# A change to a kernel

A Trainium2 kernel in raw Bass. Each change is traced through the code before it is run; then its result is given, and at the end why.

## The inputs

From the reference program:

~~~python
D_MODEL = 2048
BATCH = 1
SEQ = 256
DEPTH = 2
MEM_LEN = 256
HEAD_DIM = 128
RET_HEADS = 4
RET_WIDTH = RET_HEADS * HEAD_DIM
RET_CHUNK = 128
MLA_HEADS = 4
MLA_NOPE = 128
MLA_ROPE = 64
MLA_V = 128
MLA_Q_RANK = 384
MLA_KV_RANK = 128
MLA_WIDTH = MLA_HEADS * MLA_V
ATTN_BLOCK = 128
MLSTM_HEADS = 4
MLSTM_WIDTH = MLSTM_HEADS * HEAD_DIM
MLSTM_CHUNK = 128
CONV_WIDTH = 4
MEM_HEADS = 4
MEM_WIDTH = MEM_HEADS * HEAD_DIM
MIX_WIDTH = RET_WIDTH + MLA_WIDTH + MLSTM_WIDTH + MEM_WIDTH
ROPE_THETA = 10000.0
LN_EPS = 1e-5
RMS_EPS = 1e-6
DEEPNORM_ALPHA = (2 * DEPTH) ** 0.25
DEEPNORM_BETA = (8 * DEPTH) ** -0.25
IN_SPLITS = (RET_WIDTH, RET_WIDTH, RET_WIDTH,
             MLA_Q_RANK, MLA_KV_RANK, MLA_ROPE,
             MLSTM_WIDTH, MLSTM_WIDTH, MLSTM_WIDTH,
             MLSTM_HEADS, MLSTM_HEADS,
             MEM_WIDTH,
             MIX_WIDTH)
IN_WIDTH = sum(IN_SPLITS)
kernel_name = "hymba_ret_mla_mlstm_deepnorm"
_drawn_inputs = setup_inputs
def setup_inputs(seed: int = 0) -> dict:
    key = jax.random.key(seed)
    ks = jax.random.split(key, 24)
    f32 = jnp.float32
    def nrm(k, shape, std):
        return jax.random.normal(k, shape, f32) * std
    def gain(k, shape):
        return 1.0 + 0.02 * jax.random.normal(k, shape, f32)
    L = DEPTH
    return {
        "x": nrm(ks[0], (BATCH, SEQ, D_MODEL), 1.0),
        "mem": nrm(ks[1], (BATCH, MEM_LEN, D_MODEL), 1.0),
        "positions": jnp.tile(jnp.arange(SEQ, dtype=jnp.int32)[None, :], (BATCH, 1)),
        "w_in": nrm(ks[2], (L, D_MODEL, IN_WIDTH), D_MODEL ** -0.5),
        "ret_norm_g": gain(ks[3], (L, RET_WIDTH)),
        "mla_q_norm_g": gain(ks[4], (L, MLA_Q_RANK)),
        "mla_w_uq": nrm(ks[5], (L, MLA_Q_RANK, MLA_HEADS * (MLA_NOPE + MLA_ROPE)), MLA_Q_RANK ** -0.5),
        "mla_kv_norm_g": gain(ks[6], (L, MLA_KV_RANK)),
        "mla_w_ukv": nrm(ks[7], (L, MLA_KV_RANK, MLA_HEADS * (MLA_NOPE + MLA_V)), MLA_KV_RANK ** -0.5),
        "ml_conv_w": nrm(ks[8], (L, CONV_WIDTH, MLSTM_WIDTH), CONV_WIDTH ** -0.5),
        "ml_conv_b": nrm(ks[9], (L, MLSTM_WIDTH), 0.02),
        "ml_w_q": nrm(ks[10], (L, MLSTM_HEADS, HEAD_DIM, HEAD_DIM), HEAD_DIM ** -0.5),
        "ml_w_k": nrm(ks[11], (L, MLSTM_HEADS, HEAD_DIM, HEAD_DIM), HEAD_DIM ** -0.5),
        "ml_i_bias": nrm(ks[12], (L, MLSTM_HEADS), 0.1),
        "ml_f_bias": jnp.linspace(3.0, 6.0, MLSTM_HEADS, dtype=f32)[None, :] + nrm(ks[13], (L, MLSTM_HEADS), 0.1),
        "ml_skip": gain(ks[14], (L, MLSTM_WIDTH)),
        "ml_norm_g": gain(ks[15], (L, MLSTM_WIDTH)),
        "w_mem_kv": nrm(ks[16], (L, D_MODEL, 2 * MEM_WIDTH), D_MODEL ** -0.5),
        "w_out": nrm(ks[17], (L, MIX_WIDTH, D_MODEL), DEEPNORM_BETA * MIX_WIDTH ** -0.5),
        "ln_g": gain(ks[18], (L, D_MODEL)),
        "ln_b": nrm(ks[19], (L, D_MODEL), 0.02),
    }
def setup_inputs(seed=0):
    import zlib
    import numpy as np
    out = dict(_drawn_inputs(seed))
    spreads = {}
    factors = {'mem': 3.695,
     'ret_norm_g': 8.0,
     'mla_q_norm_g': 8.0,
     'mla_kv_norm_g': 8.0,
     'ml_conv_b': 8.0,
     'ml_i_bias': 64.0,
     'ml_skip': 23.343,
     'ml_norm_g': 8.0,
     'w_mem_kv': 3.553}
    for name, (base, spread) in spreads.items():
        noise = np.random.default_rng([zlib.crc32(name.encode()), seed]).standard_normal(out[name].shape)
        drawn = base * np.exp(spread * noise) if base else spread * noise
        out[name] = __import__('jax').numpy.asarray(drawn.astype(out[name].dtype))
    for name, factor in factors.items():
        out[name] = (out[name] * factor).astype(out[name].dtype)
    return out
~~~

## The kernel

This version passes the check below. Parts that the changes do not touch are left out, as marked.

~~~python
from contextlib import ExitStack
import numpy as np
import concourse.bass as bass
from concourse import mybir
F32 = mybir.dt.float32
F32R = mybir.dt.float32r
I32 = mybir.dt.int32
ALU = mybir.AluOpType
ACT = mybir.ActivationFunctionType
AX = mybir.AxisListType
P = 128
DEPTH = 2
D_MODEL = 2048
SEQ = 256
MEM_LEN = 256
HEADS = 4
HD = 128
NOPE, ROT = 128, 64
QRANK, KVRANK = 384, 128
TAPS = 4
NT = SEQ // P
KT = D_MODEL // P
# ... lines 23 to 26 left out
ALPHA = (2 * DEPTH) ** 0.25
# ... lines 28 to 33 left out
_names = ("rq", "rk", "rv", "aq", "akv", "ape", "lx", "lv", "lo", "li", "lf", "cq", "z")
# ... lines 35 to 42 left out
CHUNKS = [("memv", W, "tok"), *_halves("memk", "lx", "cq"),
          ("akv", AKV_W, "tok"), ("aq", QRANK - QHEAD, "tok"), ("lv", W, "tok"), ("lo", W, "tok"),
# ... lines 45 to 47 left out
NCH = len(CHUNKS)
CI = {c[0]: i for i, c in enumerate(CHUNKS)}
# ... lines 50 to 53 left out
SPAN = [KT // 2 if layout == "feat" else KT for _, _, layout in CHUNKS]
WIDTH = [2 * w if layout == "feat" else w for _, w, layout in CHUNKS]
SLOT_AT = np.concatenate([[0], np.cumsum(SPAN)]).tolist()
PLACE = [(c, k) for c in range(NCH) for k in range(SPAN[c])]
SLOTS = len(PLACE)
PAIRS = SLOTS // 2
RAW = 4
RING = 5
AHEAD = 4
CHUNK_AT = np.concatenate([[0], np.cumsum([n * P * w for n, w in zip(SPAN, WIDTH)])]).tolist()
C_RETG, C_CG, C_CONVW, C_CONVB, C_SKIP, C_MLG, C_IB, C_FB = 0, 4, 8, 24, 28, 32, 36, 37
C_LNG, C_LNB = 38, 38 + KT
NCOLS = 38 + 2 * KT
# ... lines 67 to 70 left out
FR, FM = HD // 2, ROT // 2
PE_AT = {}
FIRST_PE, FIRST_ACT, FIRST_DVE = {}, {}, {}
LATER_PE, LATER_ACT, LATER_DVE = {}, {}, {}
def _put(table, slot, *step):
    table.setdefault(slot, []).append(step)
# ... lines 77 to 89 stand in the diff
        (119, "ml_out", 0), (121, "ml_out", 1), (127, "ml_out", 2), (129, "ml_out", 3),
        (131, "mla_qr", 0), (132, "mla_qr", 1), (133, "mla_kn", 0), (135, "mla_kn", 1),
        (136, "mla_qn", 0), (138, "mla_qn", 1), (140, "mla_v", 0), (142, "mla_v", 1), (143, "qrT", 0),
        (150, "cellT", 0), (151, "cellT", 1),
# ... lines 94 to 97 left out
    _put(PE_AT, _s, *_step)
NBANK = 4
ACT_AT = {}
for _j in range(8):
    _put(LATER_ACT, 8 + 3 * _j // 2, "normalise", _j)
# ... lines 103 to 112 stand in the diff
for _s, *_step in [
        (28, "part", "memk", 0), (36, "part", "memk", 1), (44, "part", "lx", 0), (52, "part", "lx", 1),
        (60, "part", "cq", 0), (68, "part", "cq", 1),
        (188, "part", "z3_", 0), (196, "part", "z3_", 1), (204, "part", "z2_", 0), (212, "part", "z2_", 1),
# ... lines 117 to 123 stand in the diff
        (138, "mla_kn", 0), (140, "mla_kn", 1), (141, "mla_qn", 0), (143, "mla_qn", 1),
        (145, "mla_v", 0), (147, "mla_v", 1), (149, "qrT", 0),
        (160, "rqT", 0), (161, "rqT", 1), (176, "rkT", 0), (178, "rkT", 1),
        (180, "rv", 0), (181, "rv", 1),
# ... lines 128 to 131 left out
    _put(ACT_AT, _s, *_step)
DVE_AT = {}
for _j in range(8):
    _put(LATER_DVE, 21 + 2 * _j, "x_lo", _j)
# ... lines 136 to 148 stand in the diff
for _s, *_step in [
        (20, "memv", 0), (22, "memv", 1),
        (29, "joined", "memk", 0), (37, "joined", "memk", 1), (45, "joined", "lx", 0), (53, "joined", "lx", 1),
        (61, "joined", "cq", 0), (69, "joined", "cq", 1),
# ... lines 153 to 155 left out
        (123, "lo", "wukv", 0), (125, "lo", "wukv", 1), (128, "lo", "ckvT", 0),
        (31, "lo", "memk", 0), (39, "lo", "memk", 1), (63, "lo", "cq", 0), (71, "lo", "cq", 1),
# ... lines 158 to 176 left out
    _put(DVE_AT, _s, *_step)
HI_STEPS = [step for slot in sorted(ACT_AT) for step in ACT_AT[slot] if step[0] in ("memk", "cq", "mem_pT", "wukv", "ckvT")]
for _c in range(NOUT - 1):
    if _c < NOUT - 2:
        _put(DVE_AT, SLOT_AT[OUT0 + _c + 1] + 4, "residual", _c)
    else:
        _put(FIRST_DVE, SLOT_AT[OUT0 + _c + 1] + 4, "residual", _c)
        _put(LATER_DVE, SLOT_AT[OUT0 + _c + 1] + 4 + 6, "residual", _c, 0)
        _put(LATER_DVE, SLOT_AT[OUT0 + _c + 1] + 4 + 9, "residual", _c, 1)
def _both(own, every):
    return {t: own.get(t, []) + every.get(t, []) for t in {*own, *every}}
PE_STEPS = [_both(own, PE_AT) for own in (FIRST_PE, LATER_PE)]
ACT_STEPS = [_both(own, ACT_AT) for own in (FIRST_ACT, LATER_ACT)]
# ... lines 190 to 196 stand in the diff
FINAL = [(i, n) for i in range(NT) for n in range(0, D_MODEL, FINAL_WIDTH[i])]
def pair_at(m):
    c, k = PLACE[2 * m]
    w = WIDTH[c]
    return CHUNK_AT[c] + k * P * w, w
def two_pi_parts():
    first = 6.28125
    second = 253.0 / 2 ** 17
    return first, second, 2.0 * np.pi - first - second
PI_IN = 3.1415925
class Signal:
    def __init__(self, sem, per_layer, before=0, step=1):
        self.sem, self.per_layer, self.before, self.step = sem, per_layer, before, step
    def at(self, layer, i):
        return layer * (self.per_layer * self.step) + (self.before + i + 1) * self.step
def build_trunk(nc, a, out):
    ctx = ExitStack()
    with ctx:
        def sb(name, shape, dt=F32):
            return ctx.enter_context(nc.sbuf_tensor(name, shape, dt))
        def signal(name, per_layer, before=0, step=1):
            return Signal(ctx.enter_context(nc.semaphore(name)), per_layer, before, step)
        X = sb("X", [P, NT, D_MODEL])
        xx = sb("xx", [P, KT, 2, SEQ], F32R)
# ... lines 221 to 223 left out
        mm = sb("mm", [P, KT, 2, MEM_LEN], F32R)
        mh, ml = mm[:, :, 0, :], mm[:, :, 1, :]
        with nc.sbuf_tensor("Yr", [P, 1024], F32R) as Yr:
            pass
        Y = sb("Y", [P, KT * SEQ])
        raw = sb("raw", [P, RAW, 2 * 512])
        hi, lo = sb("hi", [P, RING, 512], F32R), sb("lo", [P, RING, 512], F32R)
# ... lines 231 to 234 left out
        for i in range(10):
            size = {0: NT * HEADS * (HD + 1), 3: 4 * (SEQ + PAD)}.get(i, 4 * SEQ)
            with nc.sbuf_tensor(f"B{i}r", [P, 4 * SEQ], F32R) as same_place:
# ... lines 238 to 240 left out
        qrT = sb("qrT", [P, 2, SEQ])
        krr = sb("krr", [P, NT, P])
        krT = sb("krT", [P, 2, SEQ])
# ... lines 244 to 264 left out
        memT = [B[i][:, 0:4 * SEQ] for i in range(4)]
# ... lines 266 to 274 left out
        LX = B[3][:, 0:4 * (SEQ + PAD)].rearrange("p (j t) -> p j t", j=4)
# ... lines 276 to 281 left out
        row = [B[6][0:HEADS, r * SEQ:(r + 1) * SEQ] for r in range(4)]
# ... lines 283 to 292 left out
        ckvp = pTl[:, 0, 0:SEQ], pTl[:, 0, SEQ:2 * SEQ]
# ... lines 294 to 297 left out
        yT = Y[:, :].rearrange("p (k t) -> p k t", k=KT)
        junk = tmp
        early = [Br[i][:, :].rearrange("p (a k t) -> p a k t", a=2, k=2) for i in (1, 2, 3, 0)]
        def y_part(part, j):
            if j < len(early):
                return early[j][:, part, :, :]
            return (xh, xl)[part][:, OUT_ORDER[2 * j]:OUT_ORDER[2 * j] + 2, :]
        ident = ident_buf[:, :]
        decay = const[:, K_DECAY:K_DECAY + HEADS * TRI].rearrange("p (h c) -> p h c", h=HEADS)
        tri, big = const[:, K_TRI:K_TRI + TRI], const[:, K_BIG:K_BIG + TRI]
# ... lines 308 to 313 stand in the diff
        acc_read = [signal(f"acc_read{p}", 0, before=2) for p in range(2)]
        joined, lo_part = signal("joined", 14), signal("lo_part", 14)
        kq_split = signal("kq_split", 4)
        silu_done = signal("silu_done", 8)
        job_done = signal("job_done", 0)
        bank_read = [signal(f"bank_read{b}", 0, before=1) for b in range(NBANK)]
# ... lines 320 to 326 stand in the diff
        ready = signal("ready", 0)
        cols_in = signal("cols_in", 1, step=16)
        lw_in = signal("lw_in", 1, step=16)
        mlaw_in = signal("mlaw_in", 2, step=16)
        gb0_in, gb_in = signal("gb0_in", 0, step=16), signal("gb_in", 0, step=16)
# ... lines 332 to 342 left out
        mrow_out, mrow_in = signal("mrow_out", 1, step=16), signal("mrow_in", 1, step=16)
# ... lines 344 to 358 left out
        stored = signal("stored", 0, step=16)
        dve_own, act_own = signal("dve_own", 0), signal("act_own", 0)
        def stand_alone(eng):
            eng.sem_inc(alone.sem, 1)
        def stays(l, t):
            return l == DEPTH - 1 and t >= SLOT_AT[LAST]
        def place(l, t, ring):
            if stays(l, t):
                return (ml if ring is hi else mh)[:, t - SLOT_AT[LAST], 0:WIDTH[LAST]]
            return ring[:, t % RING, 0:WIDTH[PLACE[t][0]]]
        def A_out3(b):
            return acc[:, acc_turn(DEPTH - 1, LAST - 1)[1], b, :]
# ... lines 371 to 375 left out
        def wait_job(eng, l, *jobs):
            eng.wait_ge(job_done.sem, job_done.at(0, max(JOB[(l, *job)] for job in jobs)))
        def wait_read(eng, l, *jobs):
            last = {}
            for job in jobs:
                b, u = bank_of(l, job)
                last[b] = max(u, last.get(b, 0))
            for b, u in last.items():
# ... lines 384 to 389 stand in the diff
            return divmod(l * NCH + c, 2)
        def wait_acc_free(eng, l, c):
            n, p = acc_turn(l, c)
            eng.wait_ge(acc_read[p].sem, acc_read[p].at(0, 2 * n - 1))
        def wait_acc_read(eng, l, c, halves=2):
            n, p = acc_turn(l, c)
            eng.wait_ge(acc_read[p].sem, acc_read[p].at(0, 2 * n + halves - 1))
        def acc_sem(l, name):
            return acc_read[acc_turn(l, CI[name])[1]].sem
        def A(l, name, i):
            return acc[:, acc_turn(l, CI[name])[1], i, :]
        JOINED = [("memk", 0), ("memk", 1), ("lx", 0), ("lx", 1), ("cq", 0), ("cq", 1),
                  *((f"z{g}_", q) for g in (3, 2, 1, 0) for q in range(2))]
        def wait_joined(eng, l, name, q):
            eng.wait_ge(joined.sem, joined.at(l, JOINED.index((name, q))))
        def sums(name, q):
            if name == "lx":
                return LX[:, 2 * q:2 * q + 2, PAD:PAD + SEQ]
# ... lines 408 to 410 left out
        def operand(l, name, i):
# ... lines 412 to 420 left out
                return bank(l, (name, i)), pTh[:, i % 2, :], pTl[:, i % 2, :], free_bank(l, name, i)
            return A(l, "memv", i), mV[0][:, i, :], mV[1][:, i, :], acc_sem(l, "memv")
        block = ctx.enter_context(nc.Block())
        def load_x(eng, cb):
# ... lines 425 to 454 stand in the diff
                    if l == 0 and m in (5, 6, 7, 8):
                        q = m - 5
                        sp.dma_start(Y[:, q * 1024:(q + 1) * 1024], a["x_t"][:, q * 1024:(q + 1) * 1024])\
                          .then_inc(xT_in[q].sem, 16)
                    if l == 0 and m == 9:
                        sp.dma_start(pos[:, :], a["pos"]).then_inc(rotary_in.sem, 16)
                        sp.dma_start(freq[:, :], a["freq"]).then_inc(rotary_in.sem, 16)
                    if l == 0 and m == 14:
                        sp.dma_start(ident, a["ident"]).then_inc(ident_in.sem, 16)
                    if l == 0 and m == 16:
                        sp.dma_start(const[:, :], a["const"]).then_inc(const_in.sem, 16)
                    if l == 0 and m in (64, 68, 72, 76):
                        load_x(sp, (m - 64) // 4)
                    if m == 20:
                        sp.dma_start(B[6][:, 0:1024], a["lw"][l:l + 1, :].rearrange("o (p n) -> p (o n)", p=P))\
                          .then_inc(lw_in.sem, 16)
                    if m == 24:
                        if l == 0:
                            sp.wait_ge(x_lo.sem, x_lo.at(0, 7))
                        else:
                            sp.wait_ge(y_lo.sem, y_lo.at(l - 1, 7))
                        sp.dma_start(Y[:, 0:1024], a["wukv"][l:l + 1, :].rearrange("o (p n) -> p (o n)", p=P))\
                          .then_inc(mlaw_in.sem, 16)
                        sp.dma_start(Y[:, 1024:3328], a["wuq"][l:l + 1, :].rearrange("o (p n) -> p (o n)", p=P))\
                          .then_inc(mlaw_in.sem, 16)
                    if l == 1 and m == 32:
                        wait_chunk(sp, l, CI["memk1"])
                        sp.dma_start(gb0_place[:, :], a["gb"][0:1, :].partition_broadcast(P).rearrange("p o n -> p (o n)"))\
                          .then_inc(gb0_in.sem, 16)
                    if m == 54:
                        sp.wait_ge(scan_done.sem, scan_done.at(l, 0))
                        sp.dma_start(a["mrow"], row[1]).then_inc(mrow_out.sem, 16)
                    if m == 57:
                        sp.wait_ge(mrow_out.sem, mrow_out.at(l, 0))
                        wait_job(sp, l, ("mem_out", 1))
                        sp.dma_start(B[9][:, 0:1024], a["mrow"].rearrange("h t -> (h t)").partition_broadcast(P))\
                          .then_inc(mrow_in.sem, 16)
                    if l == DEPTH - 1 and m == 136:
                        sp.wait_ge(y_lo.sem, y_lo.at(l, 7))
                        sp.dma_start(Y[:, :], a["gb"][l:l + 1, :].partition_broadcast(P)
                                     .rearrange("p o n -> p (o n)")).then_inc(gb_in.sem, 16)
            for b, (i, n) in enumerate(FINAL):
                if i == 0:
                    sp.wait_ge(finished.sem, b + 1)
                elif b < 2 + BY_MATMUL:
                    sp.wait_ge(copied.sem, b - 2 + 1)
                else:
                    sp.wait_ge(finished.sem, b - BY_MATMUL + 1)
                sp.dma_start(out[i * P:(i + 1) * P, n:n + FINAL_WIDTH[i]], X[:, i, n:n + FINAL_WIDTH[i]])\
                  .then_inc(stored.sem, 16)
            sp.wait_ge(stored.sem, len(FINAL) * 16)
        @block.gpsimd
        def _(pool):
            pool.wait_ge(ready.sem, 1)
            def root(dst, src, n):
                return pool.tensor_tensor(dst, src, half[:, 0:n], ALU.pow)
            for l in range(DEPTH):
# ... lines 512 to 519 left out
                if l == DEPTH - 1:
# ... lines 521 to 524 left out
                pool.wait_ge(ln_var.sem, ln_var.at(l, 0))
                root(ln_rstd[:, :], ln_stats[:, :, 0, 0], NT).then_inc(ln_pow.sem, 1)
                pool.wait_ge(ln_mean.sem, ln_mean.at(l, 0))
                pool.wait_ge(ln_pow.sem, ln_pow.at(l, 0))
# ... lines 529 to 534 stand in the diff
            def link(ins):
# ... lines 536 to 545 stand in the diff
                    cb, i = divmod(b, 2)
                    blk = X[:, i, cb * 512:(cb + 1) * 512]
                    if b == 0:
                        act.wait_ge(ln_done.sem, ln_done.at(l, -1))
                    act.activation(blk, blk, ACT.Identity, scale=ln_rstd[:, i:i + 1], bias=ln_shift[:, i:i + 1])\
                       .then_inc(normed.sem, 1)
                def rotary(_):
# ... lines 553 to 556 left out
                def x_hi_(j):
                    if l == 0:
                        act.wait_ge(xT_in[j // 2].sem, 16)
                        act.activation(xh[:, 2 * j:2 * j + 2, :], xT0[:, j, :].rearrange("p (k t) -> p k t", k=2),
                                       ACT.Copy).then_inc(x_hi.sem, 1)
# ... lines 562 to 568 left out
                def y_hi_(j):
# ... lines 570 to 575 left out
                    act.activation(y_part(0, j), yT[:, k:k + 2, :], ACT.Copy).then_inc(y_hi.sem, 1)
                def hi_of(name):
                    def go(i):
                        if name == "mem_pT":
                            wait_job(act, l, (name, i), *([("mem_out", 0)] if i >= 2 else []))
                        elif name == "wukv":
                            act.wait_ge(mlaw_in.sem, mlaw_in.at(l, 1))
                            wait_job(act, l, ("mem_out", 1))
                        elif name == "ckvT":
# ... lines 585 to 587 left out
                        src, part, _, _ = operand(l, name, i)
                        act.activation(part, src, ACT.Copy).then_inc(hi_part.sem, 1)
                    return go
                def part_(name, q):
# ... lines 592 to 599 left out
                    act.activation(sums(name, q), acc[:, acc_turn(l, c)[1], :, SEQ:2 * SEQ], ACT.Copy)\
                       .then_inc(lo_part.sem, 1)
                def mem_exp(h):
# ... lines 603 to 609 left out
                    e.then_inc(free_bank(l, "mem_scores", h), 1)
# ... lines 611 to 645 left out
                def pair(name, dst):
                    def evacuate(i):
                        wait_job(act, l, (name, i))
                        act.activation(dst[:, 2 * i:2 * i + 2, :], bank(l, (name, i)).rearrange("p (j t) -> p j t", j=2),
                                       ACT.Copy).then_inc(free_bank(l, name, i), 1)
                    return evacuate
                def ml_fold(_):
                    wait_job(act, l, ("ml_fold", 0))
                    act.wait_ge(conv_done.sem, conv_done.at(l, 0))
                    act.activation(qk[:, :, :], bank(l, ("ml_fold", 0)).rearrange("p (h d) -> p h d", h=HEADS), ACT.Copy)\
                       .then_inc(free_bank(l, "ml_fold", 0), 1)
                def softplus(_):
# ... lines 658 to 660 left out
                def gate_floor(_):
# ... lines 662 to 666 left out
                def lv(i):
                    wait_chunk(act, l, CI["lv"])
                    act.wait_ge(ones_done.sem, ones_done.at(l, 0))
                    act.activation(lv1[:, i, :, 0:HD], A(l, "lv", i).rearrange("p (h e) -> p h e", h=HEADS), ACT.Copy)\
                       .then_inc(acc_sem(l, "lv"), 1)
                def lo_(i):
                    wait_chunk(act, l, CI["lo"])
                    act.activation(sigo[:, i, :], A(l, "lo", i), ACT.Sigmoid).then_inc(acc_sem(l, "lo"), 1)
                def rv_(i):
                    wait_chunk(act, l, CI["rv"])
                    act.activation(rv[:, i, :], A(l, "rv", i), ACT.Copy).then_inc(acc_sem(l, "rv"), 1)
                def kpeT(_):
                    wait_job(act, l, ("kpeT", 0))
                    for r in range(2):
                        half_ = slice(r * ROT, (r + 1) * ROT)
                        m = act.activation(krT[half_, r, :], bank(l, ("kpeT", 0))[half_, 0:SEQ], ACT.Copy)
                    m.then_inc(free_bank(l, "kpeT", 0), 1)
                def mla_v(i):
                    wait_job(act, l, ("mla_v", 1))
                    act.activation(mlaV[:, i, :], bank(l, ("mla_v", i)), ACT.Copy).then_inc(free_bank(l, "mla_v", i), 1)
                def qrT_(_):
                    wait_job(act, l, ("qrT", 0))
                    act.activation(qrT[:, :, :], bank(l, ("qrT", 0)).rearrange("p (j t) -> p j t", j=2), ACT.Copy)\
                       .then_inc(free_bank(l, "qrT", 0), 1)
                def turned(name, dst):
                    def evacuate(i):
                        wait_job(act, l, (name, i))
                        act.activation(dst[:, :, i * P:(i + 1) * P], bank(l, (name, i)).rearrange("p (h t) -> p h t", h=HEADS),
                                       ACT.Copy).then_inc(free_bank(l, name, i), 1)
                    return evacuate
                def silu(g, i):
                    wait_joined(act, l, f"z{g}_", i)
                    act.activation(sums(f"z{g}_", i), sums(f"z{g}_", i), ACT.Silu).then_inc(silu_done.sem, 1)
                steps = {"m_hi": m_hi, "normalise": normalise, "rotary": rotary, "x_hi": x_hi_, "y_hi": y_hi_, "memk": hi_of("memk"), "wukv": hi_of("wukv"), "ckvT": hi_of("ckvT"),
                         "cq": hi_of("cq"), "part": part_, "mem_exp": mem_exp, "mem_pT": hi_of("mem_pT"),
                         "mla_exp": mla_exp, "mla_pT": mla_pT, "silu_conv": silu_conv, "akv": akv, "aq": aq,
                         "ml_q": pair("ml_q", lqT), "ml_fold": ml_fold, "softplus": softplus,
                         "gate_floor": gate_floor, "ml_decay": ml_decay, "lv": lv, "lo": lo_, "rv": rv_,
                         "kpeT": kpeT, "mla_kn": pair("mla_kn", knT), "mla_qn": pair("mla_qn", qnT),
# ... lines 706 to 719 stand in the diff
            l = DEPTH - 1
            act.wait_ge(ln_pow.sem, ln_pow.at(l, 1))
            act.activation(tmp[:, 0:P], ident, ACT.Copy, scale=ln_rstd[:, 1:2]).then_inc(diag_done.sem, 1)
            for b in range(BY_MATMUL):
                act.wait_ge(scaled.sem, b + 1)
                act.activation(X[:, 1, b * 512:(b + 1) * 512], A_out3(b), ACT.Copy).then_inc(copied.sem, 1)
        @block.tensor
        def _(pe):
            pe.sem_inc(tile_used.sem, RING)
            pe.wait_ge(ready.sem, 1)
            for _ in range(2):
                pe.matmul(work[:, NBANK - 1, :], tmp[:, 0:P], tmp[:, :], start=True, stop=True)
            for l in range(DEPTH):
# ... lines 733 to 737 left out
                def turn(dst, src):
                    return pe.transpose(dst, src, ident[0:src.shape[0], 0:src.shape[0]])
                def product(o, a_, b_, start=True, stop=True):
                    (ah, al), (bh, bl) = a_, b_
                    pe.matmul(o, ah, bh, start=start, stop=False)
                    pe.matmul(o, al, bh, start=False, stop=False)
                    return pe.matmul(o, ah, bl, start=False, stop=stop)
# ... lines 745 to 755 left out
                def mem_scores(h):
                    if h == 0:
                        pe.wait_ge(kq_split.sem, kq_split.at(l, 3))
                    o = take("mem_scores", h)
# ... lines 760 to 772 left out
                def mem_out(q):
                    wait_acc_read(pe, l, CI["memv"])
# ... lines 775 to 783 left out
                def ml_fold(_):
# ... lines 785 to 789 left out
                def ml_q(q):
                    if q == 0:
                        wait_read(pe, l, ("ml_fold", 0))
# ... lines 793 to 832 left out
                def ml_scores(h):
                    if h == 0:
                        wait_read(pe, l, ("ml_q", 0), ("ml_q", 1))
# ... lines 836 to 904 left out
                def mla_out(q):
# ... lines 906 to 908 left out
                    for h in (2 * q, 2 * q + 1):
                        c = (h % 2) * 256
                        pe.matmul(o[:, c:c + 256], mlaV[:, 0, h * HD:(h + 1) * HD], probT[:, h % 2, 0:256],
                                  start=True, stop=False, skip_group_check=True)
                        m = pe.matmul(o[:, c + P:c + 256], mlaV[:, 1, h * HD:(h + 1) * HD], probT[:, h % 2, 256:TRI],
                                      start=False, stop=True, skip_group_check=True)
                    m.then_inc(job_done.sem, 1)
                def turn_heads(name, src):
                    def turned(i):
                        pe.wait_ge(roped.sem, roped.at(l, i + (2 if name == "rkT" else 0)))
                        o = take(name, i)
                        for h in range(HEADS):
                            m = turn(o[:, h * P:(h + 1) * P], src[:, i, h * HD:(h + 1) * HD])
# ... lines 922 to 928 left out
                def ret_out(q):
# ... lines 930 to 932 left out
                    for h in (2 * q, 2 * q + 1):
                        pt, c, v = probT[:, h % 2, :], (h % 2) * 256, slice(h * HD, (h + 1) * HD)
# ... lines 935 to 946 left out
                steps = {"xT": xT, "mem_scores": mem_scores, "mem_pT": mem_pT, "mem_out": mem_out,
                         "ml_fold": ml_fold, "ml_q": ml_q, "gateT": gateT,
# ... lines 949 to 954 left out
                for t in range(SLOTS if l < DEPTH - 1 else SLOT_AT[LAST]):
                    c, k = PLACE[t]
# ... lines 957 to 959 left out
                    if c < OUT0:
                        ah, al = both_parts[:, k, 0, :], both_parts[:, k, 1, :]
                    else:
# ... lines 963 to 970 stand in the diff
                        pe.wait_ge(y_lo.sem, y_lo.at(l, k // 2))
                    pe.wait_ge(hi_done.sem, hi_done.at(l, t))
# ... lines 973 to 984 stand in the diff
                            for j in range(2):
                                q = slice(kk * FEAT + j * P, kk * FEAT + (j + 1) * P)
                                pe.matmul(acc[:, p, j, :], hi[:, s, q], x, start=k == 0 and kk == 0, stop=False,
                                          skip_group_check=True)
                        pe.wait_ge(lo_done.sem, lo_done.at(l, t))
                        for kk in range(2):
                            for j in range(2):
                                q = slice(kk * FEAT + j * P, kk * FEAT + (j + 1) * P)
                                m = pe.matmul(acc[:, p, j, 0:SEQ], lo[:, s, q], both_parts[:, 2 * k + kk, 0, :], start=False,
                                              stop=2 * k + kk == KT - 1, skip_group_check=True)
                    m.then_inc(tile_used.sem, 1)
                    for step, *args in PE_STEPS[l].get(t, ()):
                        steps[step](*args)
            l, w = DEPTH - 1, CHUNKS[LAST][1]
            p = acc_turn(l, LAST)[1]
            wait_acc_free(pe, l, LAST)
            for i in range(NT):
                o, q = acc[:, p, i, 0:w], slice(i * P, (i + 1) * P)
                for k in range(KT):
                    t = SLOT_AT[LAST] + k
                    ah, al = y_part(0, k // 2)[:, k % 2, q], y_part(1, k // 2)[:, k % 2, q]
                    if i == 0:
                        pe.wait_ge(hi_done.sem, hi_done.at(l, t))
                    pe.matmul(o, ah, place(l, t, hi), start=k == 0, stop=False)
                    pe.matmul(o, al, place(l, t, hi), start=False, stop=False)
                    if i == 0:
                        pe.wait_ge(lo_done.sem, lo_done.at(l, t))
                    m = pe.matmul(o, ah, place(l, t, lo), start=False, stop=k == KT - 1)
                m.then_inc(first_rows.sem if i == 0 else tile_used.sem, 1 if i == 0 else KT)
            wait_acc_read(pe, l, LAST - 1)
# ... lines 1015 to 1023 left out
        def _(dve):
# ... lines 1025 to 1032 left out
            dve.sem_inc(lo_done.sem, 2 * RAW)
            links = [0]
            def link(ins):
                ins.then_inc(dve_own.sem, 1)
# ... lines 1037 to 1057 stand in the diff
                    if n == 0:
                        dve.wait_ge(rotary_in.sem, 2 * 16)
                        link(dve.tensor_copy(rinv[:, 0, :], pos[:, :]))
                        for i in range(NT):
# ... lines 1062 to 1068 left out
                    if n in (4, 5, 6):
                        src = turn1.unsqueeze(1).to_broadcast([P, 2, NT, FR + FM]) if n == 4 else angle
                        link(dve.scalar_tensor_tensor(angle, whole, -two_pi_parts()[n - 4], src, ALU.mult, ALU.add))
# ... lines 1072 to 1074 left out
                def x_lo_(j):
                    dve.wait_ge(x_hi.sem, x_hi.at(l, j))
                    src, part = xT0[:, j, :].rearrange("p (k t) -> p k t", k=2), xh[:, 2 * j:2 * j + 2, :].bitcast(F32)
                    if l:
# ... lines 1079 to 1086 left out
                        src = tmp[:, :].rearrange("p (k t) -> p k t", k=2)
                    dve.tensor_tensor(xl[:, 2 * j:2 * j + 2, :], src, part, ALU.subtract).then_inc(x_lo.sem, 1)
# ... lines 1089 to 1101 left out
                def y_lo_(j):
                    k = OUT_ORDER[2 * j]
                    dve.wait_ge(y_hi.sem, y_hi.at(l, j))
                    dve.tensor_tensor(y_part(1, j), yT[:, k:k + 2, :], y_part(0, j).bitcast(F32),
                                      ALU.subtract).then_inc(y_lo.sem, 1)
                def memv(i):
                    wait_chunk(dve, l, CI["memv"])
                    src, part, rest, free = operand(l, "memv", i)
                    link(dve.tensor_copy(part, src))
                    dve.tensor_tensor(rest, src, part.bitcast(F32), ALU.subtract).then_inc(free, 1)
                def lo_of(name, i):
                    dve.wait_ge(hi_part.sem, hi_part.at(l, HI_STEPS.index((name, i))))
                    src, part, rest, free = operand(l, name, i)
                    dve.tensor_tensor(rest, src, part.bitcast(F32), ALU.subtract).then_inc(free, 1)
                def mem_max(h):
                    wait_job(dve, l, ("mem_scores", h))
                    link(dve.tensor_reduce(nmax[:, h % 2, :], bank(l, ("mem_scores", h)).rearrange("p (i k) -> p i k", i=NT),
# ... lines 1119 to 1121 left out
                def mem_norm(h):
                    wait_read(dve, l, ("mem_scores", h))
# ... lines 1124 to 1172 left out
                def kpe_rope(_):
                    dve.wait_ge(tables.sem, 1)
                    for i in range(NT):
                        src = small[:, i, 0:ROT].rearrange("p (a f) -> p a f", a=2)
# ... lines 1177 to 1186 left out
                def gates(_):
                    wait_job(dve, l, ("gateT", 0), ("ml_fold", 0))
# ... lines 1189 to 1206 left out
                def ones(_):
                    wait_job(dve, l, ("mem_scores", HEADS - 1))
# ... lines 1209 to 1218 left out
                def ml_gap(h):
# ... lines 1220 to 1228 left out
                    dve.scalar_tensor_tensor(gap[:, h % 2, 256:TRI], o[:, P:256], gcol[:, 1, h:h + 1], big[:, 256:TRI],
                                             ALU.subtract, ALU.max).then_inc(gap_done.sem, 1)
# ... lines 1231 to 1246 left out
                def cell_gate(i):
                    wait_acc_read(dve, l, CI["lo"])
# ... lines 1249 to 1342 left out
                def joined_(name, q):
                    p = acc_turn(l, CI[f"{name}{q}"])[1]
                    dve.wait_ge(lo_part.sem, lo_part.at(l, JOINED.index((name, q))))
                    dve.tensor_tensor(sums(name, q), acc[:, p, :, 0:SEQ], sums(name, q), ALU.add).then_inc(joined.sem, 1)
                    wait_joined(dve, l, name, q)
                    dve.sem_inc(acc_read[p].sem, 2)
                def gate(g, i):
                    src = {3: memo, 2: mls, 1: mlao, 0: retT}[g]
# ... lines 1351 to 1354 left out
                    dve.tensor_tensor(y, y, src[:, 2 * i:2 * i + 2, :], ALU.mult).then_inc(gated.sem, 1)
# ... lines 1356 to 1368 left out
                steps = {"angles": angles_, "lo": lo_of, "x_lo": x_lo_, "m_lo": m_lo, "gain": gain, "offset": offset, "y_lo": y_lo_, "memv": memv, "mem_max": mem_max, "mem_norm": mem_norm,
# ... lines 1370 to 1393 left out
            for i in range(NT):
                if i == 0:
                    dve.wait_ge(first_rows.sem, 1)
                else:
                    wait_chunk(dve, l, LAST)
# ... lines 1399 to 1449 left out
def kernel(**inputs):
# ... lines 1451 to 1485 left out
    maps, args = {}, {}
    for name, v in arrays.items():
        v = np.ascontiguousarray(v)
        maps[f"in_{name}"] = v
        args[name] = nc.dram_tensor(f"in_{name}", v.shape, mybir.dt.from_np(v.dtype), kind="ExternalInput").ap()
    args["mrow"] = nc.dram_tensor("mrow", (HEADS, SEQ), F32, kind="Internal").ap()
# ... lines 1492 to 1495 left out
~~~

## The check

Each version is built for the chip and then run in the instruction-level simulator with its race detector on. The run must end, and the outputs must be finite and agree with the reference within bounds. A version can fail by a data race, a semaphore race, a deadlock, NaN or inf, wrong values, a read of memory that it has not written, or a refusal by the build. The simulator fills memory that was never written with NaN and refuses most reads of bytes that still belong to an earlier tile. The race detector takes semaphore waits and drains, with what follows from them, as order. Queue order serves between TensorE's matmuls and transposes, except in the row-tile case below; on another engine it does not order a compute instruction's write after an earlier compute instruction's read, whatever the distance. It also counts as data races, when nothing orders them, two engines on one PSUM bank and 32-partition quadrant, reads included; two matmuls from different row tiles of one tiling mode into one bank and quadrant; and two Pool instructions in which different Q7 cores both read or both write the same 16 partitions, the cores being counted from each operand's start partition. A wait on an engine's compute instruction covers its earlier compute instructions. Most reads of SBUF or PSUM bytes last written under another tensor's name are refused, padding included.

## Change 1, to the kernel above

~~~diff
--- before.py
+++ after.py
@@ -77,13 +77,13 @@
 for _j in range(8):
     _put(LATER_PE, 16 + 2 * _j, "xT", _j)
 for _h in range(HEADS):
-    _put(PE_AT, 69 + 6 * _h, "mem_scores", _h)
+    _put(PE_AT, (71, 75, 81, 87)[_h], "mem_scores", _h)
     _put(PE_AT, (78, 84, 91, 98)[_h], "mem_pT", _h)
     _put(PE_AT, 153 + 6 * _h, "mla_scores", _h)
     _put(PE_AT, 162 + 6 * _h, "mla_pT", _h)
 for _s, *_step in [
         (92, "mem_out", 0), (105, "mem_out", 1),
-        (64, "ml_fold", 0), (88, "ml_q", 0), (89, "ml_q", 1),
+        (72, "ml_fold", 0), (88, "ml_q", 0), (89, "ml_q", 1),
         (91, "gateT", 0), (104, "gate_cols", 0),
         (105, "cT", 0), (107, "cT", 1), (108, "kpeT", 0),
         (110, "ml_scores", 0), (112, "ml_scores", 1), (119, "ml_scores", 2), (121, "ml_scores", 3),
@@ -103,10 +103,11 @@
     _put(LATER_ACT, 21 + 2 * _j, "x_hi", _j)
     _put(FIRST_ACT, 15 + 2 * _j, "x_hi", _j)
     if _j:
-        _put(FIRST_ACT, 2 * _j - 1, "m_hi", _j)
+        _put(FIRST_ACT, 2 * _j - 1, "m_hi", _j + 1)
+_put(FIRST_ACT, 0, "m_hi", 1)
 _put(FIRST_ACT, 44, "rotary", 0)
 for _h in range(HEADS):
-    _put(ACT_AT, 74 + 6 * _h, "mem_exp", _h)
+    _put(ACT_AT, (76, 80, 86, 92)[_h], "mem_exp", _h)
     _put(ACT_AT, 84 + 6 * _h + _h // 2, "mem_pT", _h)
     _put(ACT_AT, 158 + 6 * _h, "mla_exp", _h)
     _put(ACT_AT, 167 + 6 * _h, "mla_pT", _h)
@@ -117,7 +118,7 @@
         (220, "part", "z1_", 0), (228, "part", "z1_", 1), (236, "part", "z0_", 0), (244, "part", "z0_", 1),
         (30, "memk", 0), (38, "memk", 1),
         (65, "silu_conv", 0), (66, "silu_conv", 1), (62, "cq", 0), (70, "cq", 1), (84, "akv", 0), (85, "akv", 1),
-        (67, "ml_fold", 0), (93, "ml_q", 0), (94, "ml_q", 1),
+        (77, "ml_fold", 0), (93, "ml_q", 0), (94, "ml_q", 1),
         (97, "softplus", 0), (100, "gate_floor", 0), (100, "aq", 0), (101, "aq", 1),
         (111, "ml_decay", 0), (112, "ml_decay", 1), (113, "kpeT", 0), (119, "ml_decay", 2), (120, "ml_decay", 3),
         (116, "lv", 0), (117, "lv", 1), (122, "wukv", 0), (124, "wukv", 1), (126, "ckvT", 0), (132, "lo", 0), (133, "lo", 1),
@@ -136,13 +137,13 @@
     _put(FIRST_DVE, 16 + 2 * _j, "x_lo", _j)
     _put(FIRST_DVE, 22 + 2 * _j, "angles", _j)
     if _j > 2:
-        _put(FIRST_DVE, 2 * _j - 1, "m_lo", _j)
+        _put(FIRST_DVE, 2 * _j - 1, "m_lo", _j + 1)
     _put(DVE_AT, 54 + _j, "conv", _j)
     _put(LATER_DVE, 225 + 2 * _j, "gain", _j)
     _put(LATER_DVE, 256 + 2 * _j, "offset", _j)
 for _h in range(HEADS):
-    _put(DVE_AT, 74 + 6 * _h, "mem_max", _h)
-    _put(DVE_AT, 76 + 6 * _h, "mem_norm", _h)
+    _put(DVE_AT, (76, 80, 86, 92)[_h], "mem_max", _h)
+    _put(DVE_AT, (78, 82, 88, 94)[_h], "mem_norm", _h)
     _put(DVE_AT, 85 + 6 * _h + _h // 2, "lo", "mem_pT", _h)
     _put(DVE_AT, 158 + 6 * _h, "mla_max", _h)
     _put(DVE_AT, 160 + 6 * _h, "mla_norm", _h)
@@ -190,7 +191,8 @@
 DVE_STEPS = [_both(own, DVE_AT) for own in (FIRST_DVE, LATER_DVE)]
 JOBS = [(l, *step) for l in range(DEPTH) for slot in sorted(PE_STEPS[l]) for step in PE_STEPS[l][slot]]
 JOB = {job: j for j, job in enumerate(JOBS)}
-MEM_PIECES = [(0, 1), (1, 1), (2, 2), (4, 2), (6, 2)]
+MEM_PIECES = [(0, 1), (1, 1), (2, 2), (4, 4), (8, 4), (12, 4)]
+MEM_PARTS = [(0, 1), (1, 1), *((k, 2) for k in range(2, KT, 2))]
 LAST = NCH - 1
 FINAL_WIDTH = [1024, 512]
 BY_MATMUL = 2
@@ -308,6 +310,7 @@
         acc = ctx.enter_context(nc.psum_tensor("acc", [P, 2, 2, 512], F32))
         work = ctx.enter_context(nc.psum_tensor("work", [P, NBANK, 512], F32))
         raw_full = [signal(f"raw_full{s}", PAIRS // RAW, step=16) for s in range(RAW)]
+        raw_tail = [signal(f"raw_tail{n}", 0, step=16) for n in range(SPAN[LAST] // 2)]
         hi_done = signal("hi_done", SLOTS)
         lo_done = signal("lo_done", SLOTS, before=2 * RAW)
         tile_used = signal("tile_used", SLOTS, before=RING)
@@ -320,7 +323,8 @@
         memb_in = [signal(f"mem_in{q}", 0, step=16) for q in range(len(MEM_PIECES))]
         rotary_in, ident_in, const_in = (signal(n, 0, step=16) for n in ("rotary_in", "ident_in", "const_in"))
         x_in = [signal(f"x_in{cb}", 0, step=16) for cb in range(4)]
-        raw_head = signal("raw_head", 0, step=16)
+        raw_head = [signal(f"raw_head{h}", 0, step=16) for h in range(2)]
+        head_hi, head_lo = signal("head_hi", 0), signal("head_lo", 0)
         xT_in = [signal(f"xT_in{q}", 0, step=16) for q in range(4)]
         mem_hi, mem_lo = signal("mem_hi", 0), signal("mem_lo", 0)
         angles, tables = signal("angles", 0), signal("tables", 0)
@@ -384,6 +388,18 @@
                 eng.wait_ge(bank_read[b].sem, bank_read[b].at(0, u))
         def free_bank(l, *job):
             return bank_read[bank_of(l, job)[0]].sem
+        def raw_place(l, m):
+            n = m - SLOT_AT[LAST] // 2
+            first = 512 if l == DEPTH - 1 and 0 <= n < RAW else 0
+            return raw[:, m % RAW, first:]
+        def raw_in(l, m):
+            n = m - SLOT_AT[LAST] // 2
+            if l == DEPTH - 1 and n >= 0:
+                return raw_tail[n].sem, 16
+            return raw_full[m % RAW].sem, raw_full[m % RAW].at(l, m // RAW)
+        def raw_free_after(l, m):
+            n = m - SLOT_AT[LAST] // 2
+            return m - (RAW if l < DEPTH - 1 or n < 0 else 3 * RAW if n < RAW else 2 * RAW)
         def wait_chunk(eng, l, c):
             eng.wait_ge(tile_used.sem, tile_used.at(l, SLOT_AT[c + 1] - 1))
         def acc_turn(l, c):
@@ -425,30 +441,30 @@
             eng.dma_start(X[:, :, cb * 512:(cb + 1) * 512],
                           a["x"][:, cb * 512:(cb + 1) * 512].rearrange("(i p) n -> p i n", p=P))\
                 .then_inc(x_in[cb].sem, 16)
-        def mem_pair(j):
-            return memT[j // 2][:, (j % 2) * 512:(j % 2 + 1) * 512].rearrange("p (k t) -> p k t", k=2)
+        def mem_part(n):
+            k, count = MEM_PARTS[n]
+            return slice(k, k + count), memT[k // 4][:, k % 4 * SEQ:(k % 4 + count) * SEQ].rearrange("p (k t) -> p k t", k=count)
+        def load_mem(eng, q):
+            k, n = MEM_PIECES[q]
+            eng.dma_start(memT[k // 4][:, k % 4 * SEQ:(k % 4 + n) * SEQ], a["mem_t"][:, k * SEQ:(k + n) * SEQ])\
+               .then_inc(memb_in[q].sem, 16)
         @block.sync
         def _(sp):
-            def load_mem(q):
-                j, n = MEM_PIECES[q]
-                at = j % 2 * 512
-                sp.dma_start(memT[j // 2][:, at:at + n * 512], a["mem_t"][:, j * 512:(j + n) * 512])\
-                  .then_inc(memb_in[q].sem, 16)
             for l in range(DEPTH):
                 for m in range(PAIRS):
-                    if l == 0 and m < 3:
-                        load_mem(m)
-                    if l == 0 and m == 4:
-                        load_mem(3)
-                        load_mem(4)
-                    sp.wait_ge(lo_done.sem, lo_done.at(l, 2 * m + 1 - 2 * RAW))
+                    if l == 0 and m in (2, 3, 4):
+                        load_mem(sp, m + 1)
+                    if l or m >= RAW:
+                        sp.wait_ge(lo_done.sem, lo_done.at(l, 2 * raw_free_after(l, m) + 1))
                     at, w = pair_at(m)
                     src = a["w"][l:l + 1, at:at + 2 * P * w].rearrange("o (p n) -> p (o n)", p=P)
                     if l == 0 and m == 0:
-                        sp.dma_start(raw[:, 0, 0:w], src[:, 0:w]).then_inc(raw_head.sem, 16)
+                        for h in range(2):
+                            part = slice(h * w // 2, (h + 1) * w // 2)
+                            sp.dma_start(raw[:, 0, part], src[:, part]).then_inc(raw_head[h].sem, 16)
                         sp.dma_start(raw[:, 0, w:2 * w], src[:, w:2 * w]).then_inc(raw_full[0].sem, 16)
                     else:
-                        sp.dma_start(raw[:, m % RAW, 0:2 * w], src).then_inc(raw_full[m % RAW].sem, 16)
+                        sp.dma_start(raw_place(l, m)[:, 0:2 * w], src).then_inc(raw_in(l, m)[0], 16)
                     if m == 4:
                         sp.dma_start(cols[:, :], a["cols"][l:l + 1, :].rearrange("o (p n) -> p (o n)", p=P))\
                           .then_inc(cols_in.sem, 16)
@@ -529,6 +545,8 @@
                 pool.tensor_tensor(ln_shift[:, :], ln_nmu[:, :], ln_rstd[:, :], ALU.mult).then_inc(ln_done.sem, 1)
         @block.scalar
         def _(act):
+            for q in range(3):
+                load_mem(act, q)
             act.wait_ge(ready.sem, 1)
             act.activation(warm[:, :], half[:, 0:1], ACT.Copy)
             links = [0]
@@ -536,10 +554,11 @@
                 ins.then_inc(act_own.sem, 1)
                 links[0] += 1
                 act.wait_ge(act_own.sem, links[0])
-            def m_hi(j):
-                q = max(q for q, (first, _) in enumerate(MEM_PIECES) if first <= j)
+            def m_hi(n):
+                k, part = mem_part(n)
+                q = max(q for q, (first, _) in enumerate(MEM_PIECES) if first <= k.start)
                 act.wait_ge(memb_in[q].sem, 16)
-                act.activation(mh[:, 2 * j:2 * j + 2, :], mem_pair(j), ACT.Copy).then_inc(mem_hi.sem, 1)
+                act.activation(mh[:, k, :], part, ACT.Copy).then_inc(mem_hi.sem, 1)
             m_hi(0)
             for l in range(DEPTH):
                 def normalise(b):
@@ -706,14 +725,20 @@
                          "mla_v": mla_v, "qrT": qrT_, "rqT": turned("rqT", rqT), "rkT": turned("rkT", rkT),
                          "silu": silu}
                 for t in range(SLOTS):
-                    w, s = WIDTH[PLACE[t][0]], (t // 2) % RAW
+                    w = WIDTH[PLACE[t][0]]
                     if l == 0 and t == 0:
-                        act.wait_ge(raw_head.sem, 16)
-                    elif t % 2 == 0 or (l == 0 and t == 1):
-                        act.wait_ge(raw_full[s].sem, raw_full[s].at(l, t // 2 // RAW))
+                        act.wait_ge(raw_head[0].sem, 16)
+                        act.activation(hi[:, 0, 0:w // 2], raw[:, 0, 0:w // 2], ACT.Copy).then_inc(head_hi.sem, 1)
+                        act.wait_ge(raw_head[1].sem, 16)
+                        act.activation(hi[:, 0, w // 2:w], raw[:, 0, w // 2:w], ACT.Copy).then_inc(hi_done.sem, 1)
+                        for name, *args in ACT_STEPS[l].get(t, ()):
+                            steps[name](*args)
+                        continue
+                    if t % 2 == 0 or (l == 0 and t == 1):
+                        act.wait_ge(*raw_in(l, t // 2))
                     if not stays(l, t):
                         act.wait_ge(tile_used.sem, tile_used.at(l, t - RING))
-                    act.activation(place(l, t, hi), raw[:, s, (t % 2) * w:(t % 2 + 1) * w], ACT.Copy)\
+                    act.activation(place(l, t, hi), raw_place(l, t // 2)[:, (t % 2) * w:(t % 2 + 1) * w], ACT.Copy)\
                        .then_inc(hi_done.sem, 1)
                     for name, *args in ACT_STEPS[l].get(t, ()):
                         steps[name](*args)
@@ -963,8 +988,28 @@
                         ah, al = y_part(0, k // 2)[:, k % 2, :], y_part(1, k // 2)[:, k % 2, :]
                     if k == 0:
                         wait_acc_free(pe, l, c)
-                    if l == 0 and name == "memv" and k % 2 == 0:
-                        pe.wait_ge(mem_lo.sem, k // 2 + 1)
+                    if l == 0 and name == "memv" and (k % 2 == 0 or k == 1):
+                        pe.wait_ge(mem_lo.sem, [first for first, _ in MEM_PARTS].index(k) + 1)
+                    if l == 0 and t == 0:
+                        for h in range(2):
+                            part = slice(h * w // 2, (h + 1) * w // 2)
+                            if h == 0:
+                                pe.wait_ge(head_hi.sem, 1)
+                            else:
+                                pe.wait_ge(hi_done.sem, hi_done.at(0, 0))
+                            for i in range(NT):
+                                o, q = acc[:, p, i, part], slice(i * P, (i + 1) * P)
+                                pe.matmul(o, ah[:, q], hi[:, s, part], start=h == 0, stop=False, skip_group_check=True)
+                                pe.matmul(o, al[:, q], hi[:, s, part], start=False, stop=False, skip_group_check=True)
+                            if h == 0:
+                                pe.wait_ge(head_lo.sem, 1)
+                            else:
+                                pe.wait_ge(lo_done.sem, lo_done.at(0, 0))
+                            for i in range(NT):
+                                m = pe.matmul(acc[:, p, i, part], ah[:, i * P:(i + 1) * P], lo[:, s, part],
+                                              start=False, stop=False, skip_group_check=True)
+                        m.then_inc(tile_used.sem, 1)
+                        continue
                     if name == "lx0":
                         pe.wait_ge(x_lo.sem, x_lo.at(l, k))
                     if c == OUT0 and k % 2 == 0:
@@ -973,12 +1018,12 @@
                     if layout == "tok":
                         for i in range(NT):
                             o, q = acc[:, p, i, 0:w], slice(i * P, (i + 1) * P)
-                            pe.matmul(o, ah[:, q], hi[:, s, 0:w], start=k == 0, stop=False)
-                            pe.matmul(o, al[:, q], hi[:, s, 0:w], start=False, stop=False)
+                            pe.matmul(o, ah[:, q], hi[:, s, 0:w], start=k == 0, stop=False, skip_group_check=name == "memv")
+                            pe.matmul(o, al[:, q], hi[:, s, 0:w], start=False, stop=False, skip_group_check=name == "memv")
                         pe.wait_ge(lo_done.sem, lo_done.at(l, t))
                         for i in range(NT):
                             m = pe.matmul(acc[:, p, i, 0:w], ah[:, i * P:(i + 1) * P], lo[:, s, 0:w],
-                                          start=False, stop=k == KT - 1)
+                                          start=False, stop=k == KT - 1, skip_group_check=name == "memv")
                     else:
                         for kk in range(2):
                             x = both_parts[:, 2 * k + kk, :, :].rearrange("p a t -> p (a t)")
@@ -1037,21 +1082,30 @@
                 links[0] += 1
                 dve.wait_ge(dve_own.sem, links[0])
             def take_lo(l, t):
-                w, s = WIDTH[PLACE[t % SLOTS][0]], (t // 2) % RAW
+                w = WIDTH[PLACE[t % SLOTS][0]]
                 dve.wait_ge(hi_done.sem, hi_done.at(l, t))
                 if not stays(l, t):
                     dve.wait_ge(tile_used.sem, tile_used.at(l, t - RING))
                 at = (l + t // SLOTS, t % SLOTS)
-                dve.tensor_tensor(place(*at, lo), raw[:, s, (t % 2) * w:(t % 2 + 1) * w],
+                dve.tensor_tensor(place(*at, lo), raw_place(at[0], at[1] // 2)[:, (t % 2) * w:(t % 2 + 1) * w],
                                   place(*at, hi).bitcast(F32), ALU.subtract).then_inc(lo_done.sem, 1)
-            def m_lo(j):
-                dve.wait_ge(mem_hi.sem, j + 1)
-                dve.tensor_tensor(ml[:, 2 * j:2 * j + 2, :], mem_pair(j), mh[:, 2 * j:2 * j + 2, :].bitcast(F32),
-                                  ALU.subtract).then_inc(mem_lo.sem, 1)
-            for j, tiles in ((0, (0, 1)), (1, (2, 3)), (2, ())):
-                m_lo(j)
-                for t in tiles:
-                    take_lo(0, t)
+            def m_lo(n):
+                k, part = mem_part(n)
+                dve.wait_ge(mem_hi.sem, n + 1)
+                dve.tensor_tensor(ml[:, k, :], part, mh[:, k, :].bitcast(F32), ALU.subtract).then_inc(mem_lo.sem, 1)
+            m_lo(0)
+            dve.wait_ge(head_hi.sem, 1)
+            dve.tensor_tensor(lo[:, 0, 0:256], raw[:, 0, 0:256], hi[:, 0, 0:256].bitcast(F32), ALU.subtract)\
+               .then_inc(head_lo.sem, 1)
+            dve.wait_ge(hi_done.sem, hi_done.at(0, 0))
+            dve.tensor_tensor(lo[:, 0, 256:512], raw[:, 0, 256:512], hi[:, 0, 256:512].bitcast(F32), ALU.subtract)\
+               .then_inc(lo_done.sem, 1)
+            m_lo(1)
+            take_lo(0, 1)
+            m_lo(2)
+            take_lo(0, 2)
+            take_lo(0, 3)
+            m_lo(3)
             for l in range(DEPTH):
                 def angles_(n):
                     turns, magic = 1.0 / (2.0 * np.pi), 12582912.0
~~~

### Trace

1. Inventory, in diff order.
- Tables: PE `mem_scores` 0 moves from slot 69 to 71 (1 to 3 stay at 75, 81, 87). `ml_fold` moves from 64 to 72.
- ACT table: `m_hi` is renumbered, with part 1 at slot 0. `mem_exp` 0 goes 74→76, `ml_fold` 67→77.
- DVE table: `m_lo` is renumbered; `mem_max` 0 goes 74→76, `mem_norm` 0 76→78.
- `MEM_PIECES` counts k-tiles; `MEM_PARTS` is new.
- New semaphores: `raw_tail` (8 if the last chunk spans 16), two `raw_head`, `head_hi`, `head_lo`, and one more `memb_in`.
- Helpers `raw_place`, `raw_in`, `raw_free_after`.
- `load_mem` partly on the ACT queue; SP waits changed.
- ACT, PE and DVE split tile 0 into halves; the DVE prologue is reordered.

2. Mem parts. `MEM_PARTS` is (0,1),(1,1),(2,2),(4,2)…(14,2): nine, n = 0..8. ACT runs `m_hi(0)` before the loop, 1 at slot 0, then `_j + 1` = 2..8 at slots 1, 3, …, 13. DVE runs `m_lo` 0..3 in the prologue and 4..8 at slots 5..13. Each waits `mem_hi >= n + 1`, matching ACT's order. PE waits index+1: k=0→1, k=1→2, k=2→3, k=4→4, k=14→9. Every part is produced once and k=15 is covered by 9.

3. Mem loads. The old address was `memT[j // 2]` at `(j % 2) * 512`; the new is `memT[k // 4]` at `k % 4 * SEQ`, the same layout. Piece (4,4) fills all of memT[1], (12,4) all of memT[3]. No piece crosses a buffer. Piece chosen for part n=3 (k=4): q=3; for k=14: q=5. ACT issues q 0..2, SP issues 3, 4, 5 at m = 2, 3, 4, the last before SP's first wait. Each piece has its own semaphore reaching 16. The DMAs were unguarded before at m=0 too; memT is first written by them.

4. Could a wait elsewhere on `mem_lo` count eight parts? None is printed. Later reuse of B[3] by `lx` sums runs after `wait_chunk`-style waits, and PE has by then waited `mem_lo >= 9` for k=14, so the printed path is ordered.

5. Tile 0. Width is 512 for memv. DMA halves [0:256], [256:512] signal separate semaphores; [512:1024] signals raw_full[0], awaited at t=1. ACT writes the first half, increments `head_hi`, then the second, increments `hi_done`. DVE follows: `lo[0:256]` after `head_hi`, `lo[256:512]` after `hi_done`. PE waits head_hi, head_lo, hi_done, lo_done in turn. `al` of part 0 comes from `mem_lo >= 1`, which covers mem_hi.

6. Does h=1 without `start` lose or add stale data? Each `acc[:, p, i, :]` is 512 fp32, one 2 KiB bank. At h=0 the first matmul of bank i has start True. The Trainium skill's PSUM page says that clears the written bits of the whole bank over the written quadrants. M is 128, so all four are covered. At h=1 the first `ah` product finds clear bits at columns 256:512 and overwrites; `al` and `lo` add. Tile 1 has start False (k=1) and adds over all 512 columns. The sum is exact, and stop comes at k=15.

7. `continue` on PE skips `PE_STEPS` at t=0: the printed entries start far later. ACT's branch runs its steps itself, so `m_hi(1)` is not lost. `tile_used` gets its one increment from the last matmul; TensorE completes in order.

8. Prologue cycle? DVE: m_lo(0), halves, m_lo(1) needs ACT slot 0, take_lo(1) needs hi(1), m_lo(2) needs ACT slot 1, take_lo 2 and 3, m_lo(3) needs ACT slot 3. ACT writes hi(0..4) freely: `tile_used.at(0, -1)` = 5, given by PE's opening increment. hi(5) needs value 6, from PE tile 0, which needs only m_lo(0) and the halves. PE tile 4 needs m_lo(3), already in the prologue. No cycle.

9. SP's wait is dropped for l=0, m<4. It formerly asked `lo_done` for 2, 4, 6, 8, met by DVE's opening increment of 8. The four raw slots have no earlier printed user. From m=4, l=0 the wait is `lo_done.at(0, 1)`, as before. At l=1, m=0: index -7 gives SLOTS+2, the end of pair PAIRS-4 of layer 0.

10. Tail. `place` puts the last chunk in `ml` and `mh` rows of 256, so its width is at most 256, and two tiles fit 512 columns. For n=0..3 the DMA writes raw[.., 512:1024] after pair m-12; for n=4..7 it writes [0:512] after m-8. Is the upper half idle in pairs m-4 and m-8? That needs chunk LAST-1 to be 256 wide, spanning 8 pairs; its width stands in omitted lines. Output width 2048 with a 256 tail fits 3×512 + 256 + 256, and the `3 * RAW` constant agrees with it. Then n=0 to 3 wait on LAST-2's final four pairs, one each, the last upper-half users, and n=4 on pair n=-4, the last lower-half user; n=0's upper bytes are disjoint from n=4's.

11. Lo done implies hi done, since DVE waits hi_done before reading. `raw_in` gives ACT raw_tail[n] at 16, one increment each. `take_lo` uses `raw_place(at[0], at[1] // 2)`, so tiles taken for layer 1 from layer 0's loop get the right place. raw_full counts are not consumed after the tail of layer 1.

12. Slot moves. Order of jobs becomes ms0, fold, ms1, pT0, ms2, pT1, ms3. If banks go round by job, ms2 needs ms0's bank (mem_exp at 76, before 81), pT1 needs fold's (ACT 77, before 84), ms3 needs ms1's (80, before 87). `bank_of` and `JOB` are computed from the tables, so waits follow. mem_scores(0) at 71 waits kq_split, ending with DVE `lo cq 1` at 71, which follows ACT 70: forward only.

13. pT0 at PE 78 needs mem_norm(0) at DVE 78, needing mem_exp(0) at ACT 76, needing ms0 at 71: ACT slot 76 needs only tile 71. ml_fold's product is read at ACT 77, and ml_q at 88 waits `wait_read` of it.

14. Who overwrites `ml_fold`'s operands later? `gates` waits job ml_fold before the rows in B[6] overwrite lw. `mem_scores(0)` no longer implies the fold is done, but `ones` waits on score 3, issued after it. The destinations of `mem_exp` and the place of `qk` are left out; nothing printed collides.

15. Forecast. No fault follows from printed lines. The riskiest new access is the tail DMA into raw's upper half while LAST-1 is still being read; `raw_free_after` with `3 * RAW`, and the disjoint columns, close it given the 256 width. The remaining doubt is the hidden aliasing around the moved fold. A pass is expected.

Verdict before the run: it passes the check (chance of passing: 83 in 100).

### Result

The version passed the check. It also gave the right result on a Trainium2 chip.

## Why change 1 passed

A near version failed with a semaphore race:

~~~text
SemaphoreRace: SP (I-714) increments semaphore 100:raw_full0 from 1248 to 1264 and is not ordered after Activation (I-2815)'s wait for it >= 1248, which can be met by SP (I-706) (incremented it to 1248) and also by this update: on hardware the wait may pass after either.
~~~

From that version to this one:

~~~diff
--- before.py
+++ after.py
@@ -311,5 +311,5 @@
         work = ctx.enter_context(nc.psum_tensor("work", [P, NBANK, 512], F32))
         raw_full = [signal(f"raw_full{s}", PAIRS // RAW, step=16) for s in range(RAW)]
-        raw_tail = [signal(f"raw_tail{n}", 0, step=16) for n in range(RAW)]
+        raw_tail = [signal(f"raw_tail{n}", 0, step=16) for n in range(SPAN[LAST] // 2)]
         hi_done = signal("hi_done", SLOTS)
         lo_done = signal("lo_done", SLOTS, before=2 * RAW)
@@ -395,6 +395,6 @@
         def raw_in(l, m):
             n = m - SLOT_AT[LAST] // 2
-            if l == DEPTH - 1 and n >= RAW:
-                return raw_tail[n - RAW].sem, 16
+            if l == DEPTH - 1 and n >= 0:
+                return raw_tail[n].sem, 16
             return raw_full[m % RAW].sem, raw_full[m % RAW].at(l, m // RAW)
         def raw_free_after(l, m):
~~~

The fragile place is the early tail DMA on SP. For `n` of 0 to 3 `raw_free_after` returns `m - 3 * RAW`, so SP may issue pair `m` while pair `m - 4` is still unread. The bytes are apart, provided that the chunk before the last is 256 wide: `first` is 512. The semaphore must be apart too, since nothing orders the new fill after the completion of pair `m - 4`'s fill. `return raw_tail[n].sem, 16` with `n >= 0` gives every tail pair its own, raised once.

The near version used `raw_tail` only for `n >= RAW`. Pairs `n` = 0 to 3 still raised `raw_full[m % RAW]`, the semaphore that pair `m - 4` raises and Activation awaits. The message shows that: Activation waits for 1248, SP I-706 raises to 1248, and SP I-714 raises to 1264 with no order after that wait. These are increments 78 and 79, likely pairs `n` = -4 and `n` = 0. In ordinary pairs the wait for `lo_done` of `m - RAW` orders them, since VectorE waits for `hi_done`, which follows Activation's wait.

The rule is the message's. The Trainium skill's DMA page also warns that two in-flight DMAs sharing a semaphore can satisfy a wait before the earlier one has landed. The passing version also ran right on a chip; the near version's chip behaviour is not run.

The trace in hindsight. The forecast was right. Step 11 decided it with "raw_tail[n] at 16, one increment each", but it did not ask why the tail needs its own semaphores: the loosened wait of step 10 would leave a shared `raw_full` unordered. Step 15 named the bytes as the riskiest access and passed over that.



Step 10 rested on a guessed 256 width for the chunk before the last, step 12 on banks taken in turn, step 7 on left-out PE entries, and steps 4 and 14 on left-out aliasing. The pass settles those doubts as regards this check. The message's 1264 fits 40 pairs per raw slot and layer with a last chunk of 16 slots: 40 + 38 + 1 = 79 increments of 16.

To carry over. When a DMA into a ring slot is let go before the previous fill of that slot is consumed, check its completion semaphore as well as its bytes: if it shares the earlier fill's semaphore and is not ordered after that fill's completion either, the consumer's wait can be met by either.
